# A change to a kernel

A Trainium2 kernel in raw Bass. Each change is traced through the code before it is run; then its result is given, and at the end why.

## The inputs

From the reference program:

~~~python
D_MODEL = 1024
BATCH = 1
SEQ = 256
DEPTH = 1
DEC_BATCH = 8
DEC_SEQ = 8
PAST_LEN = 1024
PAGE_SIZE = 128
GLA_HEADS = 4
GLA_DK = D_MODEL // 2 // GLA_HEADS
GLA_DV = D_MODEL // GLA_HEADS
GLA_LOWRANK = 16
GLA_GATE_NORM = 16.0
GLA_CHUNK = 16
MOBA_HEADS = 8
MOBA_HD = 64
MOBA_BLOCK = 256
MOBA_TOPK = 3
MOBA_QCHUNK = 16
ROPE_THETA = 10000.0
N_EXPERTS = 32
TOP_K = 4
D_FF = D_MODEL
SWIGLU_LIMIT = 7.0
SWIGLU_ALPHA = 1.702
MOE_BLOCK = 128
EPS = 1e-6
GLA_KW = GLA_HEADS * GLA_DK
GLA_VW = GLA_HEADS * GLA_DV
MOBA_W = MOBA_HEADS * MOBA_HD
IN_SPLITS = (GLA_KW, GLA_KW, GLA_VW, GLA_VW, GLA_LOWRANK, MOBA_W, MOBA_W, MOBA_W, D_MODEL, D_MODEL)
IN_WIDTH = 2 * GLA_KW + 2 * GLA_VW + GLA_LOWRANK + 3 * MOBA_W + 2 * D_MODEL
kernel_name = 'hybrid_gla_moba_moe_decode_step'
_drawn_inputs = setup_inputs
def setup_inputs(seed: int = 0) -> dict:
    key = jax.random.key(seed)
    ks = jax.random.split(key, 32)
    n_pages = PAST_LEN // PAGE_SIZE
    n_used = DEC_BATCH * n_pages
    n_pool = n_used + (n_used + 3) // 4
    def nrm(k, shape, scale):
        return jax.random.normal(k, shape, jnp.float32) * scale
    D = D_MODEL
    return {
        'x_prompt': nrm(ks[0], (BATCH, SEQ, D), 1.0),
        'x_sample': nrm(ks[1], (DEC_BATCH, DEC_SEQ, D), 1.0),
        'cache_k': nrm(ks[2], (DEPTH, n_pool, PAGE_SIZE, MOBA_HEADS, MOBA_HD), 1.0),
        'cache_v': nrm(ks[3], (DEPTH, n_pool, PAGE_SIZE, MOBA_HEADS, MOBA_HD), 1.0),
        'state_gla': nrm(ks[4], (DEPTH, DEC_BATCH, GLA_HEADS, GLA_DK, GLA_DV), 1.0),
        'page_table': jax.random.permutation(ks[5], n_pool)[:n_used].reshape(DEC_BATCH, n_pages).astype(jnp.int32),
        'c_prompt': nrm(ks[6], (BATCH, D), 1.0),
        'c_sample': nrm(ks[7], (DEC_BATCH, D), 1.0),
        'w_ada': nrm(ks[8], (DEPTH, D, 6 * D), D ** -0.5),
        'b_ada': nrm(ks[9], (DEPTH, 6 * D), 0.01),
        'g_norm1': 1.0 + nrm(ks[10], (DEPTH, D), 0.02),
        'w_in': nrm(ks[11], (DEPTH, D, IN_WIDTH), D ** -0.5),
        'w_gla_a2': nrm(ks[12], (DEPTH, GLA_LOWRANK, GLA_KW), GLA_LOWRANK ** -0.5),
        'b_gla_a2': nrm(ks[13], (DEPTH, GLA_KW), 0.1),
        'g_gla_head': 1.0 + nrm(ks[14], (DEPTH, GLA_DV), 0.02),
        'w_proj_gla': nrm(ks[15], (DEPTH, GLA_VW, D), GLA_VW ** -0.5),
        'w_proj_moba': nrm(ks[16], (DEPTH, MOBA_W, D), MOBA_W ** -0.5),
        'w_out': nrm(ks[17], (DEPTH, D, D), D ** -0.5),
        'g_norm2': 1.0 + nrm(ks[18], (DEPTH, D), 0.02),
        'w_router': nrm(ks[19], (DEPTH, D, N_EXPERTS), D ** -0.5),
        'b_router': nrm(ks[20], (DEPTH, N_EXPERTS), 0.01),
        'w_gate_up': nrm(ks[21], (DEPTH, N_EXPERTS, D, 2 * D_FF), D ** -0.5),
        'b_gate_up': nrm(ks[22], (DEPTH, N_EXPERTS, 2 * D_FF), 0.01),
        'w_down': nrm(ks[23], (DEPTH, N_EXPERTS, D_FF, D), D_FF ** -0.5),
        'b_down': nrm(ks[24], (DEPTH, N_EXPERTS, D), 0.01),
        'g_final': 1.0 + nrm(ks[25], (D,), 0.02),
    }
def setup_inputs(seed=0):
    import zlib
    import numpy as np
    out = dict(_drawn_inputs(seed))
    spreads = {}
    factors = {'g_norm1': 2.721,
     'g_gla_head': 3.607,
     'b_gate_up': 38.225,
     'b_down': 55.177,
     'g_final': 7.639,
     'g_norm2': 3.526,
     'b_router': 6.247}
    for name, (base, spread) in spreads.items():
        noise = np.random.default_rng([zlib.crc32(name.encode()), seed]).standard_normal(out[name].shape)
        drawn = base * np.exp(spread * noise) if base else spread * noise
        out[name] = __import__('jax').numpy.asarray(drawn.astype(out[name].dtype))
    for name, factor in factors.items():
        out[name] = (out[name] * factor).astype(out[name].dtype)
    return out
~~~

## The kernel

This version passes the check below. Parts that the changes do not touch are left out, as marked.

~~~python
from contextlib import ExitStack
import concourse.bass as bass
from concourse import mybir
F32 = mybir.dt.float32
I32 = mybir.dt.int32
U32 = mybir.dt.uint32
ACT = mybir.ActivationFunctionType
ALU = mybir.AluOpType
AX = mybir.AxisListType.X
P = 128
D = 1024
KD = D // P
NP_TOK, NB, LS = 256, 8, 8
NS_TOK = NB * LS
T = NP_TOK + NS_TOK
TILES = ((0, 128), (128, 128), (256, 64))
GH, DK, DV = 4, 128, 256
CH = 16
MH, HD = 8, 64
# ... lines 20 to 25 left out
LEVELS = (16, 32, 64)
CLAMP = 38.0 * GATE_NORM
EPS = 1e-6
NE, TOPK = 32, 4
BT = 64
# ... lines 31 to 37 stand in the diff
SLOT = 4096
RING = 6
PRE = 4
NMEM = 28248
# ... lines 42 to 45 left out
for _name, _n in (("ident", 128), ("ones", 128), ("gla_p", 512), ("gla_s", 64), ("rows_s", 8),
                  ("causal", 384), ("own", 512), ("cos", 96), ("sin", 96), ("before", 128), ("iota", 64), ("stack", 32),
                  ("tri", 16), ("scan", 320), ("row0", 64), ("half", 1)):
# ... lines 49 to 51 left out
def constants():
# ... lines 53 to 65 left out
    col = np.arange(64)[None, :]
    for b in range(NB):
        c["own"][:, 64 * b:64 * b + 64] = np.where((col // LS == b) & (col % LS <= r % LS), 0, NEG)
    half = HD // 2
    inv = (np.float32(1.0) / (np.float32(10000.0) ** (np.arange(half, dtype=np.float32) / np.float32(half)))).astype(np.float32)
    for t, (t0, n) in enumerate(TILES):
# ... lines 72 to 86 left out
class Steps:
    def __init__(self, engine, sem):
        self.engine, self.sem, self.fixed, self.local, self.loop, self.per = engine, sem, 0, 0, None, 0
    def link(self, ins):
        ins.then_inc(self.sem, 1)
        self.local += 1
        done = self.fixed + self.local
        self.engine.wait_ge(self.sem, done if self.loop is None else self.loop * self.per + done)
    def enter(self, loop, per):
        self.fixed, self.local, self.loop, self.per = self.fixed + self.local, 0, loop, per
    def leave(self, times):
        assert self.local == self.per, (self.local, self.per)
        self.fixed, self.local, self.loop = self.fixed + times * self.per, 0, None
def decoder_layer(nc, x_prompt, x_sample, cache_k, cache_v, state_gla, page_table, c_prompt, c_sample,
                  w_ada, b_ada, g_norm1, w_in, w_gla_a2, b_gla_a2, g_gla_head, w_proj_gla, w_proj_moba,
                  w_out, g_norm2, w_router, b_router, w_gate_up, b_gate_up, w_down, b_down, g_final, consts,
                  y_prompt, y_sample, k_prompt, v_prompt, gla_prompt, k_sample, v_sample, gla_sample):
    with ExitStack() as ctx:
        def sb(name, shape, dt=F32):
            return ctx.enter_context(nc.sbuf_tensor(name, shape, dt))
# ... lines 107 to 113 stand in the diff
        def part(base, at, *dims):
            n = 1
            for d in dims:
                n *= d
            v = base[:, at:at + n]
            if len(dims) == 2:
                v = v.rearrange("p (a b) -> p a b", b=dims[1])
            if len(dims) == 3:
                v = v.rearrange("p (a b c) -> p a b c", b=dims[1], c=dims[2])
            return v
        cst = mem[:, 0:NCST]
        def const(name):
            a, n = CST[name]
            return mem[:, a:a + n]
# ... lines 128 to 176 left out
        colC = part(mem, small + 104, 16)
        colD = part(mem, small + 120, 16)
        eps = part(mem, small + 136, 1)
# ... lines 180 to 198 left out
        m0 = o + 10752
        bias = [part(mem, m0, 3072), part(mem, m0 + 3072, 3072)]
        x_in = [part(mem, m0 + 6144, D), part(mem, m0 + 7168, D)]
        xeT = [part(mem, m0 + 8192, KD, BT), part(mem, m0 + 8704, KD, BT)]
        glu = part(mem, m0 + 9216, 512)
        lin = part(mem, m0 + 9728, 512)
        sig = part(mem, m0 + 10240, 512)
        act_m = part(mem, m0 + 10752, 512)
        actT = part(mem, m0 + 11264, 4, 2, BT)
        y_out = [part(mem, m0 + 11776, 512), part(mem, m0 + 12288, 512)]
        r0 = o + 5120
# ... lines 210 to 219 left out
        col = part(mem, r0 + 912, 3, NE)
        lg_f = part(mem, r0 + 1772, T)
        rtmp = part(mem, m0 + 9216, 3, TOPK, NE)
        row_k = part(mem, m0 + 9600, 3 * TOPK)
        col_k = part(mem, m0 + 9612, 3 * TOPK)
        row_oh = part(mem, m0 + 9624, 3 * TOPK, BT)
        col_oh = part(mem, m0 + 10392, 3 * TOPK, NCOL)
        asgf = part(mem, r0 + 1136, 3 * TOPK)
        gates = part(mem, r0 + 1148, 3, TOPK)
        gsum = part(mem, r0 + 1160, 3)
        xcmp = part(mem, r0 + 1164, NX, NE)
        gate_p = part(mem, o + 2560, D)
        gate_s = part(mem, o + 3584, D)
# ... lines 233 to 248 stand in the diff
        land = [sem(f"land{i}") for i in range(RING)]
        slot_used = sem("slot_used")
        s0_used = sem("s0_used")
        cst_in, vec_in, c_in, x_in_s, wsm_in, pt_in = (sem(n) for n in ("cst_in", "vec_in", "c_in", "x_land", "wsm_in", "pt_in"))
        dve_step, act_step, eps_sb = sem("dve_step"), sem("act_step"), sem("eps_sb")
        vecT_ps, vecT_sb, c_exp, c_silu, cT_ps, cT_sb = (sem(n) for n in ("vecT_ps", "vecT_sb", "c_exp", "c_silu", "cT_ps", "cT_sb"))
        xT_ps, xT_sb, sq_sb, ss_ps = (sem(n) for n in ("xT_ps", "xT_sb", "sq_sb", "ss_ps"))
        ada_ps, mod_rows, modT_ps, mod_done = (sem(n) for n in ("ada_ps", "mod_rows", "modT_ps", "mod_done"))
        hp_sb, h_done, hs_done, rms_sb = sem("hp_sb"), sem("h_done"), sem("hs_done"), sem("rms_sb")
        fm_ps, fm_sb, gr_sb, tm_ps, tm_sb = (sem(n) for n in ("fm_ps", "fm_sb", "gr_sb", "tm_ps", "tm_sb"))
        gla_d, gla_a, q128_sb = sem("gla_d"), sem("gla_a"), sem("q128_sb")
        kt_ps, kt_sb, km_sb, qm_sb, att_ps, att_sb, d_ps, s_new, o_part = (
            sem(n) for n in ("kt_ps", "kt_sb", "km_sb", "qm_sb", "att_ps", "att_sb", "d_ps", "s_new", "o_part"))
        o_sq, o_norm, ot_ps, ot_sb = (sem(n) for n in ("o_sq", "o_norm", "ot_ps", "ot_sb"))
        ms_ps, ms_max, ms_exp, mt_ps, mt_sb, mo_ps, mo_sb, mot_ps, mot_sb = (
            sem(n) for n in ("ms_ps", "ms_max", "ms_exp", "mt_ps", "mt_sb", "mo_ps", "mo_sb", "mot_ps", "mot_sb"))
        q_sb, kt2_ps, kt2_sb, cs_ps, cs_max, cs_exp, cp_ps, cp_a, cp_d, co_ps, co_sb, cot_ps, cot_sb = (
            sem(n) for n in ("q_sb", "kt2_ps", "kt2_sb", "cs_ps", "cs_max", "cs_exp", "cp_ps", "cp_a", "cp_d",
                             "co_ps", "co_sb", "cot_ps", "cot_sb"))
        pj_ps, pj_sb, sq2_sb, ss2_ps, rt_ps, h2t_ps, h2t_sb, h2_out = (
            sem(n) for n in ("pj_ps", "pj_sb", "sq2_sb", "ss2_ps", "rt_ps", "h2t_ps", "h2t_sb", "h2_out"))
        asg_in, lgf_ps, lgf_sb, picked, rank_ps, hot_sb, slots_ps, g_max, g_exp, ix_done, route_done = (
            sem(n) for n in ("asg_in", "lgf_ps", "lgf_sb", "picked", "rank_ps", "hot_sb", "slots_ps", "g_max", "g_exp",
                             "ix_done", "route_done"))
# ... lines 273 to 284 stand in the diff
        N_GQ, N_GK, N_TM, N_GR = 4, 5, (6, 8, 10, 12, 14), (16, 18)
        N_S0, N_BA, N_CACHE, N_PROJ = 21, 23, 27, 43
        N_PRE = 48
        w_in2 = w_in[0]
# ... lines 289 to 313 left out
        for half in range(2):
# ... lines 315 to 321 left out
        def wait_item(eng, n):
            eng.wait_ge(land[n % PRE], landed[n])
# ... lines 324 to 327 left out
        def _(sp):
# ... lines 329 to 395 left out
            def expert_slot(e, s):
                if s < PRE:
                    sp.dma_start(ring[:, s, :].rearrange("p (k n) -> p k n", k=2),
                                 w_gate_up[0, bass.ds(e, 1), 2 * P * s:2 * P * (s + 1), :].rearrange("o (k p) n -> p (o k) n", p=P)).then_inc(land[s], 16)
                else:
                    k = s - PRE
                    sp.dma_start(ring[:, s, :].rearrange("p (k n) -> p k n", k=4),
                                 w_down[0, bass.ds(e, 1), 4 * P * k:4 * P * (k + 1), :].rearrange("o (k p) n -> p (o k) n", p=P)).then_inc(land[s], 16)
            def expert_bias(e, par):
                sp.dma_start(bias[par][0:1, 0:2 * D], b_gate_up[0, bass.ds(e, 1), :]).then_inc(b_land[par], 16)
                sp.dma_start(bias[par][0:1, 2 * D:3 * D], b_down[0, bass.ds(e, 1), :]).then_inc(b_land[par], 16)
# ... lines 407 to 410 left out
            sp.dma_start(gfin, g_final.rearrange("(o d) -> o d", o=1).to_broadcast([P, D])).then_inc(gfin_in, 16)
            for t, (t0, n) in enumerate(TILES):
                sp.wait_ge(h2t_sb, 2 * t + 2)
                sp.dma_start(h2_rows[t0:t0 + n, :], h2_tok[0:n, t, :]).then_inc(h2_out, 16)
# ... lines 415 to 418 left out
            sp.wait_ge(zero_sb, 2)
# ... lines 420 to 434 left out
            with sp.If(n_extra > 0):
                with sp.Fori(0, NX) as i:
                    with sp.If(i < n_extra):
                        e = sp.value_load(eid[0:1, bass.ds(i, 1)], min_val=0, max_val=NE - 1)
                        sp.wait_ge(slot_used, (i + NE) * RING)
                        expert_bias(e, 0)
# ... lines 441 to 455 stand in the diff
            sp.wait_ge(v_out, 32)
            sp.wait_ge(gs_out, 16)
            sp.wait_ge(s0_used, 32)
        @block.tensor
        def _(pe):
            mm = nc.tensor.matmul
            def tr(out, in_, n=P):
                return nc.tensor.transpose(out, in_, ident[0:n, 0:n])
            pe.wait_ge(cst_in, 16)
            pe.wait_ge(vec_in, 80)
            tr(ps[:, 0, 0:NVEC], vraw[0:NVEC, :], NVEC).then_inc(vecT_ps, 1)
# ... lines 467 to 642 left out
            def prompt_scores(h):
# ... lines 644 to 646 left out
                bank = 2 + h % 2
# ... lines 648 to 656 left out
            def prompt_values(h):
# ... lines 658 to 660 left out
                bank, hs = 6 + h % 2, slice(h * HD, (h + 1) * HD)
# ... lines 662 to 797 left out
            for tt in range(3):
                nn, cols = TILES[tt][1], slice(NE * (tt + 1), 4 * NE)
# ... lines 800 to 804 left out
            pe.wait_ge(gate_x_sb, 1)
            for i in range(10):
                pe.wait_ge(h2t_sb, i + 3)
                for q in range(4):
                    m, cols = 4 * (i % 2) + q, slice(q * P, (q + 1) * P)
                    if i < 2:
                        last = mm(ps[:, (6 + i) % 4, cols], modT[:, 5, m, 0:1].to_broadcast([P, P]), ident, start=True, stop=True)
                    elif i < 4:
                        last = mm(ps[0:NS_TOK, (6 + i) % 4, cols], gate_x[:, m, :], ident, start=True, stop=True)
                    else:
                        t0, n = TILES[(i - 4) // 2]
                        last = tr(ps[0:n, (6 + i) % 4, cols], xT[:, m, t0:t0 + n])
                last.then_inc(h2t_ps, 1)
# ... lines 818 to 835 stand in the diff
                for s in range(PRE):
                    pe.wait_ge(land[s], weights + land0[s])
# ... lines 838 to 870 stand in the diff
                with pe.Fori(0, NX) as i:
# ... lines 872 to 881 stand in the diff
            act.wait_ge(c_in, 32)
            a.activation(cexp[0:9, :], craw[0:9, :], ACT.Exp, scale=-1.0).then_inc(c_exp, 1)
            for k in range(KD):
                act.wait_ge(xT_ps, k + 1)
                a.copy(xT[:, k, :], ps[:, 2 + k % 3, 0:T]).then_inc(xT_sb, 1)
# ... lines 887 to 889 left out
            a.activation(rstd, ps[:, 5, 0:T], ACT.Sqrt, scale=1.0 / D, bias=eps).then_inc(rms_sb, 1)
            def shifted(shift, before):
                for k in range(KD):
                    act.wait_ge(hp_sb, before + k + 1)
                    a.activation(hT[:, k, 0:NP_TOK], hT[:, k, 0:NP_TOK], ACT.Identity, bias=modT[:, shift, k, 0:1]).then_inc(h_done, 1)
            shifted(0, 0)
            for n in range(13):
                act.wait_ge(fm_ps, n + 1)
                bank = ps[:, n % 3, 0:T]
                if n == 0:
                    a.copy(gaT[0:16, :], bank[0:16, :]).then_inc(fm_sb, 1)
                elif n < 5:
                    a.copy(gqT[:, n - 1, :], bank).then_inc(fm_sb, 1)
                elif n < 9:
                    a.copy(gkT[:, n - 5, :], bank).then_inc(fm_sb, 1)
                else:
                    h = n - 9
                    a.activation(elT[:, h, :], bank, ACT.Identity, bias=vT[:, V_BA2 + h:V_BA2 + h + 1]).then_inc(fm_sb, 1)
# ... lines 908 to 910 left out
            a.activation(eqT, eqT, ACT.Ln, bias=1.0).then_inc(gla_a, 1)
            act.wait_ge(gla_d, 3)
            a.activation(ekT, eqT, ACT.Exp, scale=-1.0 / GATE_NORM).then_inc(act_step, 1)
            act.wait_ge(act_step, 2)
            a.activation(eqT, eqT, ACT.Exp, scale=1.0 / GATE_NORM).then_inc(act_step, 1)
            a.activation(e0T, bT, ACT.Exp, scale=1.0 / GATE_NORM).then_inc(gla_a, 1)
            act.wait_ge(gla_d, 4)
            a.activation(elT, elT, ACT.Exp, scale=1.0 / GATE_NORM).then_inc(gla_a, 1)
# ... lines 919 to 921 left out
            for n in range(21, 29):
                act.wait_ge(fm_ps, n + 1)
                which, p = divmod(n - 21, 4)
                a.copy((mqT, mkT)[which][:, p, :], ps[:, n % 3, 0:T]).then_inc(fm_sb, 1)
# ... lines 926 to 941 left out
            for h in range(MH):
# ... lines 943 to 949 left out
                for t, (c0, c1) in enumerate(((0, P), (P, 3 * P))):
                    last = a.activation(e[:, c0:c1], x[:, c0:c1], ACT.Exp, scale=HD ** -0.5, bias=colB[:, 2 * (h % 2) + t:2 * (h % 2) + t + 1],
                                        accum_out=colC[:, 2 * (h % 2) + t:2 * (h % 2) + t + 1])
# ... lines 953 to 961 left out
            def cache_keys(b):
                for jj in range(8):
                    act.wait_ge(kt2_ps, b * 8 + jj + 1)
                    f = jj % 2
                    a.copy(kTs[:, jj // 2, 512 * f:512 * f + 512], ps[:, jj % 4, :]).then_inc(kt2_sb, 1)
            def cache_exp(b):
# ... lines 968 to 975 left out
                a.copy(pto[0:NS_TOK, :], ps[0:NS_TOK, 2, 0:P]).then_inc(cp_a, 1)
# ... lines 977 to 982 left out
            a.activation(rstd, ps[:, 4, 0:T], ACT.Sqrt, scale=1.0 / D, bias=eps).then_inc(rms_sb, 1)
            shifted(3, KD)
            act.wait_ge(lgf_ps, 1)
            a.copy(lg_f, ps[:, 5, 0:T]).then_inc(lgf_sb, 1)
            for j in range(6):
# ... lines 988 to 990 left out
                a.copy(h2_tok[0:n, t, 512 * f:512 * f + 512], ps[0:n, j % 4, :]).then_inc(h2t_sb, 1)
            act.wait_ge(g_max, 1)
            for t, (t0, n) in enumerate(TILES):
                last = a.activation(gates[0:n, t, :], top[0:n, t, 0:TOPK], ACT.Exp, bias=colD[0:n, t:t + 1], accum_out=gsum[0:n, t:t + 1])
            last.then_inc(g_exp, 1)
            for i in range(10):
# ... lines 997 to 999 left out
                half = slice(512 * (i % 2), 512 * (i % 2) + 512)
                if i < 4:
                    n = P if i < 2 else NS_TOK
                    to = (gate_p if i < 2 else gate_s)[0:n, half]
                else:
# ... lines 1005 to 1055 stand in the diff
            st = Steps(dve, dve_step)
            link = st.link
            v.memset(eps, EPS).then_inc(eps_sb, 1)
            link(v.memset(scT, 0.0))
# ... lines 1060 to 1074 left out
            def modulation(g):
# ... lines 1076 to 1079 left out
                for j in range(4):
                    src = ps[:, 7, :].rearrange("p (c r) -> p c r", c=4)[:, :, 32 * j:32 * j + 9]
                    add = vT[:, V_BADA + 16 * g + 4 * j:V_BADA + 16 * g + 4 * j + 4, None].to_broadcast([P, 4, 9])
# ... lines 1083 to 1086 left out
            def modulated(shift):
# ... lines 1088 to 1090 left out
                v.tensor_tensor(hs, hs, modT[:, shift, :, 1:9, None].to_broadcast([P, KD, NB, LS]), ALU.add).then_inc(hs_done, 1)
# ... lines 1092 to 1125 left out
                        last = v.tensor_tensor_scan(bT[:, h, :], const("scan"), elT[:, h, :], 0.0, ALU.mult, ALU.add)
# ... lines 1127 to 1159 left out
            for n in range(15):
                c, t = divmod(n, 3)
                rows = TILES[t][1]
                dve.wait_ge(tm_ps, n + 1)
                bank = ps[0:rows, 3 + t, :]
                if t == 2:
# ... lines 1166 to 1168 left out
                    if c in (2, 3):
                        link(last)
                        bank = raw[0:rows, :]
# ... lines 1172 to 1226 left out
            def gated(t):
                t0, n = TILES[t]
# ... lines 1229 to 1302 left out
            def queries(b):
                for hh in range(2):
                    rows = slice(64 * hh, 64 * hh + 64)
# ... lines 1306 to 1339 left out
            def cache_out(b):
                dve.wait_ge(cot_ps, b + 1)
                for hh in range(2):
                    rows = slice(64 * hh, 64 * hh + 64)
# ... lines 1344 to 1346 left out
            def projected(n):
                which, m = divmod(n, KD)
                dve.wait_ge(pj_ps, n + 1)
                bank = ps[:, n % 4, 0:T]
# ... lines 1351 to 1406 left out
                    last = v.tensor_scalar(oh[:, t, k, :], const("iota")[:, 0:NE], topf[:, t, k:k + 1], None, ALU.is_equal)
# ... lines 1408 to 1424 left out
            link(v.scalar_tensor_tensor(xtra, xend, float(NE - 1), xtra, ALU.add, ALU.subtract))
            v.scalar_tensor_tensor(pos, nblk, float(-BT), pos, ALU.mult, ALU.add)
            link(v.tensor_tensor(cnt, const("iota")[:, 0:NE], xtra, ALU.subtract))
            link(v.tensor_tensor(col, col, cnt[:, None, :].to_broadcast([P, 3, NE]), ALU.mult))
            v.tensor_tensor(rtmp, oh, pos[:, :, None, :].to_broadcast([P, 3, TOPK, NE]), ALU.mult)
            link(v.tensor_tensor(col, col, nblk, ALU.add))
            v.tensor_reduce(row_k.rearrange("p (t k) -> p t k", k=TOPK), rtmp, AX, ALU.add)
            link(v.tensor_tensor(col, col, xtra[:, None, :].to_broadcast([P, 3, NE]), ALU.add))
            link(v.tensor_tensor(rtmp, oh, col[:, :, None, :].to_broadcast([P, 3, TOPK, NE]), ALU.mult))
            v.tensor_tensor(row_oh, row_k[:, :, None].to_broadcast([P, 3 * TOPK, BT]), const("iota")[:, None, :].to_broadcast([P, 3 * TOPK, BT]), ALU.is_equal)
# ... lines 1435 to 1447 stand in the diff
            link(v.tensor_scalar(cnt[0:1, 0:NX], cnt[0:1, 0:NX], float(NE - 1), None, ALU.min))
            link(v.tensor_copy(cnt[0:1, NX:NX + 1], xend[0:1, NE - 1:NE]))
            v.tensor_copy(eid[0:1, :], cnt[0:1, 0:NX + 1]).then_inc(route_done, 1)
            dve.wait_ge(g_exp, 1)
            for t, (t0, n) in enumerate(TILES):
                last = v.reciprocal(gsum[0:n, t:t + 1], gsum[0:n, t:t + 1])
            link(last)
# ... lines 1455 to 1497 stand in the diff
            g.iota(asg[:].rearrange("p (t k) -> p t k", k=TOPK), pattern=[[P * TOPK, 3], [1, TOPK]], base=-FREE, channel_multiplier=TOPK).then_inc(asg_in, 1)
            pool.wait_ge(pt_in, 16)
            def value_pages(b, par):
                n = N_CACHE + 2 * par + 1
                for j in range(NPAGES):
                    page = pool.value_load(ptab[0:1, bass.ds(b * NPAGES + j, 1)], min_val=0, max_val=cache_k.shape[1] - 1)
                    pool.dma_start(item(n)[:, j, :], v_pages[bass.ds(page, 1)].rearrange("o s n -> s (o n)")).then_inc(v_land[par], 16)
# ... lines 1505 to 1507 left out
            with pool.Fori(1, NB // 2) as i:
                for par in range(2):
                    b = i * 2 + par
                    pool.wait_ge(co_ps, b - 1)
                    pool.sem_inc(turns, 1)
                    value_pages(b, par)
            pool.wait_ge(pj_sb, 24)
            for par in range(2):
                g.memset(bias[par], 0.0).then_inc(zero_sb, 1)
            for par in range(2):
                g.memset(x_in[par], 0.0).then_inc(zero_sb, 1)
            pool.wait_ge(ix_done, 1)
            pool.wait_ge(h2_out, 48)
            pool.wait_ge(zero_sb, 4)
            def gather(par, col, turn):
                g.tensor_copy(tok_col[0:BT, par:par + 1], tok_ix[0:BT, bass.ds(col, 1)]).then_inc(ix_sb, 1)
                pool.wait_ge(ix_sb, turn)
                pool.sem_inc(turns, 1)
# ... lines 1526 to 1549 stand in the diff
            n_extra = pool.value_load(eid[0:1, NX:NX + 1], min_val=0, max_val=NX)
# ... lines 1551 to 1577 stand in the diff
_OUTS = [(1, 256, 1024), (8, 8, 1024), (1, 1, 256, 8, 64), (1, 1, 256, 8, 64), (1, 1, 4, 128, 256),
         (1, 8, 8, 8, 64), (1, 8, 8, 8, 64), (1, 8, 4, 128, 256)]
def kernel(**inputs):
    import numpy as np
# ... lines 1582 to 1586 left out
    args = [nc.dram_tensor(n, a.shape, mybir.dt.from_np(a.dtype), kind="ExternalInput").ap() for n, a in arrays.items()]
# ... lines 1588 to 1591 left out
~~~

## The check

Each version is built for the chip and then run in the instruction-level simulator with its race detector on. The run must end, and the outputs must be finite and agree with the reference within bounds. A version can fail by a data race, a semaphore race, a deadlock, NaN or inf, wrong values, a read of memory that it has not written, or a refusal by the build. The simulator fills memory that was never written with NaN and refuses most reads of bytes that still belong to an earlier tile.

## Change 1, to the kernel above

~~~diff
--- before.py
+++ after.py
@@ -31,7 +31,6 @@
 NX = 19
 NCOL = 52
 FREE = 4096
-TAIL = (2, 0, 1)
 LIMIT, ALPHA = 7.0, 1.702
 C_GQ, C_GK, C_GV, C_GR, C_GA = 0, 512, 1024, 2048, 3072
 C_MQ, C_MK, C_MV, C_BA, C_BB = 3088, 3600, 4112, 4624, 5648
@@ -107,7 +106,6 @@
         def sem(name):
             return ctx.enter_context(nc.semaphore(name))
         h2_rows = nc.dram_tensor("h2_rows", [T, D], F32, kind="Internal").ap()
-        y_rows = nc.dram_tensor("y_rows", [T * TOPK * 2, D // 2], F32, kind="Internal").ap()
         ring = sb("ring", [P, RING, SLOT])
         mem = sb("mem", [P, NMEM])
         late = ring[:, PRE:RING, :].rearrange("p a b -> p (a b)")
@@ -233,16 +231,19 @@
         gate_x = part(mem, m0 + 8192, KD, NS_TOK)
         x_res = h2_tok
         gfin = part(mem, g0 + 6144, D)
-        ysum = part(mem, m0, 3, D)
+        gate_sl = part(mem, r0 + 2100, NCOL)
+        slot_oh = part(mem, m0 + 11016, 3 * TOPK, NCOL)
+        spread = [part(mem, o, T), part(mem, o + T, T)]
+        y_gated = part(mem, o + 2 * T, D)
+        tok_row = const("scan")
         ssq = part(mem, r0 + 2092, 3)
         rinv = part(mem, r0 + 2095, 3)
         topi = sb("topi", [P, 3, 8], U32)
         asg = sb("asg", [P, 3 * TOPK], I32)
         slots = sb("slots", [P, NCOL], I32)
         tok_ix = sb("tok_ix", [P, NCOL], I32)
-        row_ix = sb("row_ix", [P, NCOL], I32)
+        tok_f = sb("tok_f", [P, NCOL])
         tok_col = sb("tok_col", [P, 2], I32)
-        row_col = sb("row_col", [P, 2], I32)
         eid = sb("eid", [P, NX + 1], I32)
         ptab = sb("ptab", [P, NB * NPAGES], I32)
         ps = ctx.enter_context(nc.psum_tensor("ps", [P, 8, 512], F32))
@@ -273,12 +274,13 @@
         v_land = [sem("v_land0"), sem("v_land1")]
         x_land = [sem("xg_land0"), sem("xg_land1")]
         b_land = [sem("b_land0"), sem("b_land1")]
-        y_sent = [sem("y_sent0"), sem("y_sent1")]
         ix_sb, xe_ps, xe_sb, glu_sb, sig_sb, act_sb, at_ps, at_sb, y_sb = (
             sem(n) for n in ("ix_sb", "xe_ps", "xe_sb", "glu_sb", "sig_sb", "act_sb", "at_ps", "at_sb", "y_sb"))
-        dve_moe, zero_sb, moe_done, y_free, gfin_in, gate_x_sb, dve_tail, pool_tail = (
-            sem(n) for n in ("dve_moe", "zero_sb", "moe_done", "y_free", "gfin_in", "gate_x_sb", "dve_tail", "pool_tail"))
-        y_in, y1_sb, x3_sb, rms3_sb, rinv_sb, out_sb = ([sem(f"{w}{t}") for t in range(3)] for w in ("y_in", "y1_sb", "x3_sb", "rms3_sb", "rinv_sb", "out_sb"))
+        dve_moe, zero_sb, gfin_in, gate_x_sb, hot2_sb, gsl_ps, gsl_sb = (
+            sem(n) for n in ("dve_moe", "zero_sb", "gfin_in", "gate_x_sb", "hot2_sb", "gsl_ps", "gsl_sb"))
+        spread_sb, comb_ps, gated_sb, sum_sb, last_ps, last_sb = (
+            sem(n) for n in ("spread_sb", "comb_ps", "gated_sb", "sum_sb", "last_ps", "last_sb"))
+        x3_sb, rms3_sb, rinv_sb, out_sb = ([sem(f"{w}{t}") for t in range(3)] for w in ("x3_sb", "rms3_sb", "rinv_sb", "out_sb"))
         turns = sem("turns")
         k_out, v_out, gs_out, y_stored = (sem(n) for n in ("k_out", "v_out", "gs_out", "y_stored"))
         N_ADA = [[0, 1, 2, 3], [7, 9, 11, 13], [15, 17, 19, 20]]
@@ -441,15 +443,11 @@
                         for s in range(RING):
                             expert_slot(e, s)
                     sp.nop()
-            sp.wait_ge(moe_done, 1)
-            for t in TAIL:
-                t0, n = TILES[t]
-                sp.dma_start(ring[0:n, t, :], y_rows[t0 * 8:(t0 + n) * 8, :].rearrange("(p a) d -> p (a d)", a=8)).then_inc(y_in[t], 16)
             for t in (0, 1, 2):
                 t0, n = TILES[t]
                 sp.wait_ge(out_sb[t], 1)
                 out = y_prompt[0, t0:t0 + n, :] if t < 2 else y_sample.rearrange("b l d -> (b l) d")
-                sp.dma_start(out, ysum[0:n, t, :]).then_inc(y_stored, 16)
+                sp.dma_start(out, x_res[0:n, t, :]).then_inc(y_stored, 16)
             sp.wait_ge(gfin_in, 16)
             sp.wait_ge(y_stored, 48)
             sp.wait_ge(k_out, 32)
@@ -818,18 +816,18 @@
             pe.wait_ge(hot_sb, 1)
             for j in range(3 * TOPK):
                 nn = TILES[j // TOPK][1]
-                last = mm(ps[0:BT, 7, 0:NCOL], row_oh[0:nn, j, :], col_oh[0:nn, j, :], start=j == 0, stop=j == 3 * TOPK - 1)
+                last = mm(ps[0:BT, 7, 0:NCOL], row_oh[0:nn, j, :], slot_oh[0:nn, j, :], start=j == 0, stop=j == 3 * TOPK - 1)
             last.then_inc(slots_ps, 1)
-            def xe_transposes(par, n, gathered):
+            def xe_transposes(par, gathered):
                 pe.wait_ge(x_land[par], gathered)
                 pe.sem_inc(turns, 1)
                 for k in range(KD):
-                    last = tr(ps[:, par, k * BT:(k + 1) * BT], x_in[par][0:BT, k * P:(k + 1) * P], BT)
+                    last = tr(ps[:, 0, k * BT:(k + 1) * BT], x_in[par][0:BT, k * P:(k + 1) * P], BT)
                 last.then_inc(xe_ps, 1)
             def gate_up_bias(par, biases):
                 pe.wait_ge(b_land[par], biases)
                 for q in range(4):
-                    out = ps[64 * (q % 2):64 * (q % 2) + 64, 2 + 2 * (q // 2) + par, :]
+                    out = ps[64 * (q % 2):64 * (q % 2) + 64, 2 + q // 2, :]
                     mm(out, const("row0"), bias[par][:, 512 * q:512 * q + 512], start=True, stop=False)
             def gate_up(par, n, weights):
                 pe.wait_ge(xe_sb, n + 1)
@@ -838,33 +836,81 @@
                     w = ring[:, s, :].rearrange("p (k n) -> p k n", k=2)
                     for k in range(2):
                         for q in range(4):
-                            out = ps[64 * (q % 2):64 * (q % 2) + 64, 2 + 2 * (q // 2) + par, :]
+                            out = ps[64 * (q % 2):64 * (q % 2) + 64, 2 + q // 2, :]
                             last = mm(out, xeT[par][:, 2 * s + k, :], w[:, k, 512 * q:512 * q + 512], start=False, stop=s == 3 and k == 1)
                     last.then_inc(slot_used, 1)
-            def down(par, n, weights):
+            def down(par, n, weights, copied):
                 pe.wait_ge(act_sb, n + 1)
                 for c in range(4):
-                    last = tr(ps[:, 6, c * P:(c + 1) * P], act_m[:, c * P:(c + 1) * P])
+                    last = tr(ps[:, 1, c * P:(c + 1) * P], act_m[:, c * P:(c + 1) * P])
                 last.then_inc(at_ps, 1)
+                pe.wait_ge(xe_sb, copied)
                 for f in range(2):
-                    mm(ps[64 * f:64 * f + 64, 7, :], const("row0"), bias[par][:, 2048 + 512 * f:2560 + 512 * f], start=True, stop=False)
+                    mm(ps[64 * f:64 * f + 64, 0, :], const("row0"), bias[par][:, 2048 + 512 * f:2560 + 512 * f], start=True, stop=False)
                 pe.wait_ge(at_sb, n + 1)
                 for s in range(2):
                     pe.wait_ge(land[PRE + s], weights)
                     w = ring[:, PRE + s, :].rearrange("p (k n) -> p k n", k=4)
                     for k in range(4):
                         for f in range(2):
-                            last = mm(ps[64 * f:64 * f + 64, 7, :], actT[:, k, s, :], w[:, k, 512 * f:512 * f + 512], start=False, stop=s == 1 and k == 3)
+                            last = mm(ps[64 * f:64 * f + 64, 0, :], actT[:, k, s, :], w[:, k, 512 * f:512 * f + 512], start=False, stop=s == 1 and k == 3)
                     last.then_inc(slot_used, 1)
+            def combine(par, t, bank, done):
+                t0, n = TILES[t]
+                for f in range(2):
+                    rows = slice(64 * f, 64 * f + 64)
+                    last = mm(ps[0:n, bank + f, :], spread[par][rows, t0:t0 + n], y_out[par][rows, :], start=True, stop=True)
+                last.then_inc(done, 1)
+            def expert(par, n, turn):
+                pe.wait_ge(y_sb, n)
+                xe_transposes(1 - par, turn * 16)
+                pe.wait_ge(spread_sb, n)
+                for t in range(2):
+                    pe.wait_ge(gated_sb, n * 3 + (t - 4))
+                    combine(1 - par, t, 4 + 2 * ((1 - par + t) % 2), comb_ps)
+                down(par, n, (n + 1) * 16, n + 2)
+                pe.wait_ge(gated_sb, n * 3 - 2)
+                pe.sem_inc(turns, 1)
+                combine(1 - par, 2, 4 + 2 * ((3 - par) % 2), comb_ps)
+                gate_up_bias(1 - par, turn * 32)
+                gate_up(1 - par, n + 1, (n + 2) * 16)
             pe.wait_ge(ix_done, 1)
             pe.wait_ge(h2t_sb, 16)
-            with pe.Fori(0, NE // 2) as i:
-                for par in range(2):
-                    n = i * 2 + par
-                    gate_up_bias(par, (i + 1) * 32)
-                    xe_transposes(par, n, (i + 1) * 16)
-                    gate_up(par, n, (n + 1) * 16)
-                    down(par, n, (n + 1) * 16)
+            gate_up_bias(0, 32)
+            pe.wait_ge(hot2_sb, 1)
+            for j in range(3 * TOPK):
+                nn = TILES[j // TOPK][1]
+                last = mm(ps[0:BT, 7, BT:BT + NCOL], row_oh[0:nn, j, :], col_oh[0:nn, j, :], start=j == 0, stop=j == 3 * TOPK - 1)
+            last.then_inc(gsl_ps, 1)
+            xe_transposes(0, 16)
+            gate_up(0, 0, 16)
+            xe_transposes(1, 16)
+            down(0, 0, 16, 2)
+            gate_up_bias(1, 32)
+            gate_up(1, 1, 32)
+            pe.wait_ge(y_sb, 1)
+            xe_transposes(0, 32)
+            pe.wait_ge(spread_sb, 1)
+            combine(0, 0, 4, comb_ps)
+            combine(0, 1, 6, comb_ps)
+            down(1, 1, 32, 3)
+            pe.wait_ge(gated_sb, 1)
+            combine(0, 2, 4, comb_ps)
+            gate_up_bias(0, 64)
+            gate_up(0, 2, 48)
+            with pe.Fori(0, NE // 2 - 2) as i:
+                expert(0, i * 2 + 2, i + 2)
+                expert(1, i * 2 + 3, i + 3)
+            expert(0, NE - 2, NE // 2)
+            n = NE - 1
+            pe.wait_ge(y_sb, n)
+            pe.wait_ge(spread_sb, n)
+            for t in range(2):
+                pe.wait_ge(gated_sb, 3 * n + t - 4)
+                combine(0, t, 4 + 2 * t, comb_ps)
+            down(1, n, (n + 1) * 16, n + 1)
+            pe.wait_ge(gated_sb, 3 * n - 2)
+            combine(0, 2, 4, comb_ps)
             pe.wait_ge(route_done, 1)
             n_extra = pe.value_load(eid[0:1, NX:NX + 1], min_val=0, max_val=NX)
             with pe.If(n_extra > 0):
@@ -872,10 +918,25 @@
                     with pe.If(i < n_extra):
                         n = i + NE
                         gate_up_bias(0, (i + (NE // 2 + 1)) * 32)
-                        xe_transposes(0, n, (i + (NE // 2 + 1)) * 16)
+                        pe.wait_ge(y_sb, n)
+                        xe_transposes(0, (i + (NE // 2 + 1)) * 16)
                         gate_up(0, n, (n + 1) * 16)
-                        down(0, n, (n + 1) * 16)
+                        down(0, n, (n + 1) * 16, n + 1)
+                        pe.wait_ge(y_sb, n + 1)
+                        pe.wait_ge(spread_sb, n + 1)
+                        pe.wait_ge(gated_sb, n * 3 - 3)
+                        combine(0, 0, 4, comb_ps)
+                        combine(0, 1, 6, comb_ps)
+                        pe.wait_ge(gated_sb, n * 3 - 2)
+                        pe.sem_inc(turns, 1)
+                        combine(0, 2, 4, comb_ps)
+                        pe.wait_ge(gated_sb, n * 3)
                     pe.nop()
+            pe.wait_ge(y_sb, NE)
+            pe.wait_ge(spread_sb, NE)
+            pe.wait_ge(gated_sb, 3 * (NE - 1))
+            for t in range(3):
+                combine(1, t, (4, 6, 2)[t], last_ps)
         @block.scalar
         def _(act):
             a = nc.scalar
@@ -1005,51 +1066,43 @@
                     n = TILES[(i - 4) // 2][1]
                     to = x_res[0:n, (i - 4) // 2, half]
                 a.copy(to, ps[0:n, (6 + i) % 4, :]).then_inc(h2t_sb, 1)
-            def expert(par, n):
+            def tokens_in(par, n):
                 act.wait_ge(xe_ps, n + 1)
-                a.copy(xeT[par], ps[:, par, :].rearrange("p (k n) -> p k n", n=BT)).then_inc(xe_sb, 1)
+                a.copy(xeT[par], ps[:, 0, :].rearrange("p (k n) -> p k n", n=BT)).then_inc(xe_sb, 1)
+            def sigmoid(n):
                 act.wait_ge(glu_sb, n + 1)
                 a.activation(sig, glu, ACT.Sigmoid, scale=ALPHA).then_inc(sig_sb, 1)
+            def act_rows(n):
                 act.wait_ge(at_ps, n + 1)
-                a.copy(actT, ps[:, 6, :].rearrange("p (c f n) -> p c f n", c=4, f=2)).then_inc(at_sb, 1)
-            with act.Fori(0, NE // 2) as i:
+                a.copy(actT, ps[:, 1, :].rearrange("p (c f n) -> p c f n", c=4, f=2)).then_inc(at_sb, 1)
+            tokens_in(0, 0)
+            with act.Fori(0, NE // 2 - 1) as i:
                 for par in range(2):
-                    expert(par, i * 2 + par)
+                    n = i * 2 + par
+                    sigmoid(n)
+                    tokens_in(1 - par, n + 1)
+                    act_rows(n)
+            sigmoid(NE - 2)
+            tokens_in(1, NE - 1)
+            act_rows(NE - 2)
+            sigmoid(NE - 1)
+            act_rows(NE - 1)
             act.wait_ge(route_done, 1)
             n_extra = act.value_load(eid[0:1, NX:NX + 1], min_val=0, max_val=NX)
             with act.If(n_extra > 0):
                 with act.Fori(0, NX) as i:
                     with act.If(i < n_extra):
-                        expert(0, i + NE)
+                        tokens_in(0, i + NE)
+                        sigmoid(i + NE)
+                        act_rows(i + NE)
                     act.nop()
-            for t in TAIL:
-                n = TILES[t][1]
-                act.wait_ge(y_in[t], 16)
-                for k in (range(TOPK) if t == 2 else (1,)):
-                    yk = ring[0:n, t, D * k:D * (k + 1)]
-                    a.activation(yk, yk, ACT.Copy, scale=gates[0:n, t, k:k + 1]).then_inc(y1_sb[t], 1)
-            for t in (0, 2, 1):
+            a.activation(colC[:, 0:1], eps, ACT.Sqrt)
+            for t in range(3):
                 n = TILES[t][1]
                 act.wait_ge(x3_sb[t], 1)
-                a.activation(ring[0:n, 3 + t, 0:D], ysum[0:n, t, :], ACT.Square, accum_out=ssq[0:n, t:t + 1]).then_inc(rms3_sb[t], 1)
+                a.activation(ring[0:n, 3 + t, 0:D], x_res[0:n, t, :], ACT.Square, accum_out=ssq[0:n, t:t + 1]).then_inc(rms3_sb[t], 1)
                 act.wait_ge(rms3_sb[t], 1)
                 a.activation(ssq[0:n, t:t + 1], ssq[0:n, t:t + 1], ACT.Sqrt, scale=1.0 / D, bias=eps[0:n]).then_inc(rms3_sb[t], 1)
-            act.wait_ge(rinv_sb[2], 1)
-            a.activation(ring[0:NS_TOK, 2, 0:D], ysum[0:NS_TOK, 2, :], ACT.Copy, scale=rinv[0:NS_TOK, 2:3]).then_inc(rms3_sb[2], 1)
-        def combined(v, eng, link, t):
-            n = TILES[t][1]
-            eng.wait_ge(y_in[t], 16)
-            eng.wait_ge(y1_sb[t], 1)
-            y = ring[0:n, t, :].rearrange("p (k d) -> p k d", k=TOPK)
-            acc = ysum[0:n, t, :]
-            link(v.scalar_tensor_tensor(acc, y[:, 0, :], gates[0:n, t, 0:1], y[:, 1, :], ALU.mult, ALU.add))
-            for k in range(2, TOPK):
-                link(v.scalar_tensor_tensor(acc, y[:, k, :], gates[0:n, t, k:k + 1], acc, ALU.mult, ALU.add))
-            link(v.tensor_tensor(acc, acc, gate_p[0:n, :], ALU.mult))
-            v.tensor_tensor(acc, acc, x_res[0:n, t, :], ALU.add).then_inc(x3_sb[t], 1)
-        def final_norm(v, t):
-            n = TILES[t][1]
-            v.scalar_tensor_tensor(ysum[0:n, t, :], ysum[0:n, t, :], rinv[0:n, t:t + 1], gfin[0:n, :], ALU.mult, ALU.mult).then_inc(out_sb[t], 1)
         @block.vector
         def _(dve):
             v = nc.vector
@@ -1435,13 +1488,16 @@
             link(v.tensor_reduce(col_k.rearrange("p (t k) -> p t k", k=TOPK), rtmp, AX, ALU.add))
             link(v.tensor_tensor(col_oh, col_k[:, :, None].to_broadcast([P, 3 * TOPK, NCOL]),
                                  const("iota")[:, None, 0:NCOL].to_broadcast([P, 3 * TOPK, NCOL]), ALU.is_equal))
-            v.tensor_tensor(col_oh, col_oh, asgf[:, :, None].to_broadcast([P, 3 * TOPK, NCOL]), ALU.mult).then_inc(hot_sb, 1)
+            v.tensor_tensor(slot_oh, col_oh, asgf[:, :, None].to_broadcast([P, 3 * TOPK, NCOL]), ALU.mult).then_inc(hot_sb, 1)
             dve.wait_ge(slots_ps, 1)
             for half in range(2):
                 last = v.tensor_scalar(slots[BT * half:BT * half + BT, :], ps[0:BT, 7, 0:NCOL], float(FREE), None, ALU.add)
             link(last)
-            v.tensor_scalar(tok_ix[0:BT, :], slots[0:BT, :], 2, None, ALU.logical_shift_right)
-            v.tensor_scalar(row_ix[:], slots[:], 2.0, const("half"), ALU.mult, ALU.add).then_inc(ix_done, 1)
+            v.tensor_scalar(tok_ix[:], slots[:], 2, None, ALU.logical_shift_right).then_inc(ix_done, 1)
+            dve.wait_ge(ix_done, 1)
+            v.tensor_copy(tok_f[:], tok_ix[:])
+            for b in range(T // 64):
+                v.tensor_scalar(tok_row[:, 64 * b:64 * b + 64], const("iota"), 64.0 * b, None, ALU.add)
             link(v.tensor_tensor(xcmp[0:1], xend[0:1, None, :].to_broadcast([1, NX, NE]),
                                  const("iota")[0:1, 0:NX, None].to_broadcast([1, NX, NE]), ALU.is_le))
             link(v.tensor_reduce(cnt[0:1, 0:NX], xcmp[0:1], AX, ALU.add))
@@ -1455,43 +1511,94 @@
             for t, (t0, n) in enumerate(TILES):
                 last = v.tensor_scalar(gates[0:n, t, :], gates[0:n, t, :], gsum[0:n, t:t + 1], None, ALU.mult)
             link(last)
-            def expert(par, n):
+            for t0, t1, n in ((0, 2, P), (2, 3, NS_TOK)):
+                js = slice(TOPK * t0, TOPK * t1)
+                g = gates[0:n, t0:t1, :].rearrange("p t k -> p (t k)")[:, :, None].to_broadcast([n, TOPK * (t1 - t0), NCOL])
+                last = v.tensor_tensor(col_oh[0:n, js, :], col_oh[0:n, js, :], g, ALU.mult)
+            last.then_inc(hot2_sb, 1)
+            def activated(n):
                 dve.wait_ge(slot_used, n * RING + PRE)
-                v.tensor_scalar(glu, ps[:, 2 + par, :], LIMIT, None, ALU.min).then_inc(glu_sb, 1)
-                v.tensor_scalar(lin, ps[:, 4 + par, :], LIMIT, -LIMIT, ALU.min, ALU.max).then_inc(dve_moe, 1)
+                v.tensor_scalar(glu, ps[:, 2, :], LIMIT, None, ALU.min).then_inc(glu_sb, 1)
+                v.tensor_scalar(lin, ps[:, 3, :], LIMIT, -LIMIT, ALU.min, ALU.max).then_inc(dve_moe, 1)
                 dve.wait_ge(dve_moe, n * 2 + 1)
                 dve.wait_ge(glu_sb, n + 1)
                 v.scalar_tensor_tensor(lin, lin, 1.0, glu, ALU.add, ALU.mult).then_inc(dve_moe, 1)
                 dve.wait_ge(dve_moe, n * 2 + 2)
                 dve.wait_ge(sig_sb, n + 1)
                 v.tensor_tensor(act_m, lin, sig, ALU.mult).then_inc(act_sb, 1)
+            def expert_rows(par, n):
                 dve.wait_ge(slot_used, n * RING + RING)
-                dve.wait_ge(y_free, n + 1)
-                v.tensor_copy(y_out[par], ps[:, 7, :]).then_inc(y_sb, 1)
-            with dve.Fori(0, NE // 2) as i:
+                v.tensor_copy(y_out[par], ps[:, 0, :]).then_inc(y_sb, 1)
+                v.tensor_scalar(spread[par], tok_row, tok_f[:, bass.ds(n, 1)], gate_sl[:, bass.ds(n, 1)], ALU.is_equal, ALU.mult).then_inc(spread_sb, 1)
+            def summed(t, bank):
+                n = TILES[t][1]
+                g = (gate_s if t == 2 else gate_p)[0:n, :]
+                return (v.tensor_tensor(y_gated[0:n, :].rearrange("p (f d) -> p f d", f=2), ps[0:n, bank:bank + 2, :],
+                                        g.rearrange("p (f d) -> p f d", f=2), ALU.mult),
+                        lambda: v.tensor_tensor(x_res[0:n, t, :], x_res[0:n, t, :], y_gated[0:n, :], ALU.add))
+            def add_rows(t, bank, tiles):
+                dve.wait_ge(comb_ps, tiles + 1)
+                dve.wait_ge(sum_sb, tiles)
+                first, second = summed(t, bank)
+                first.then_inc(gated_sb, 1)
+                dve.wait_ge(gated_sb, tiles + 1)
+                second().then_inc(sum_sb, 1)
+            activated(0)
+            dve.wait_ge(gsl_ps, 1)
+            for half in range(2):
+                last = v.tensor_copy(gate_sl[BT * half:BT * half + BT, :], ps[0:BT, 7, BT:BT + NCOL])
+            last.then_inc(gsl_sb, 1)
+            dve.wait_ge(gsl_sb, 1)
+            expert_rows(0, 0)
+            activated(1)
+            dve.wait_ge(comb_ps, 1)
+            first, second = summed(0, 4)
+            first.then_inc(gated_sb, 1)
+            dve.wait_ge(gated_sb, 1)
+            second().then_inc(sum_sb, 1)
+            add_rows(1, 6, 1)
+            expert_rows(1, 1)
+            add_rows(2, 4, 2)
+            with dve.Fori(0, NE // 2 - 1) as i:
                 for par in range(2):
-                    expert(par, i * 2 + par)
+                    n = i * 2 + (2 + par)
+                    activated(n)
+                    add_rows(0, 6 - 2 * par, n * 3 - 3)
+                    add_rows(1, 4 + 2 * par, n * 3 - 2)
+                    dve.wait_ge(comb_ps, n * 3 - 3)
+                    expert_rows(par, n)
+                    add_rows(2, 6 - 2 * par, n * 3 - 1)
+            dve.wait_ge(sum_sb, 3 * (NE - 1))
             dve.wait_ge(route_done, 1)
             n_extra = dve.value_load(eid[0:1, NX:NX + 1], min_val=0, max_val=NX)
             with dve.If(n_extra > 0):
                 with dve.Fori(0, NX) as i:
                     with dve.If(i < n_extra):
-                        expert(0, i + NE)
+                        n = i + NE
+                        activated(n)
+                        dve.wait_ge(comb_ps, n * 3 - 3)
+                        expert_rows(0, n)
+                        add_rows(0, 4, n * 3 - 3)
+                        add_rows(1, 6, n * 3 - 2)
+                        add_rows(2, 4, n * 3 - 1)
+                        dve.wait_ge(sum_sb, n * 3)
+                        dve.sem_inc(turns, 1)
                     dve.nop()
             dve.wait_ge(gfin_in, 16)
-            st = Steps(dve, dve_tail)
-            def row_rms(t):
+            for t in range(3):
+                dve.wait_ge(last_ps, t + 1)
+                if t:
+                    dve.wait_ge(x3_sb[t - 1], 1)
+                first, second = summed(t, (4, 6, 2)[t])
+                first.then_inc(last_sb, 1)
+                dve.wait_ge(last_sb, t + 1)
+                second().then_inc(x3_sb[t], 1)
+            for t in range(3):
+                n = TILES[t][1]
                 dve.wait_ge(rms3_sb[t], 2)
-                n = TILES[t][1]
                 v.reciprocal(rinv[0:n, t:t + 1], ssq[0:n, t:t + 1]).then_inc(rinv_sb[t], 1)
                 dve.wait_ge(rinv_sb[t], 1)
-            combined(v, dve, st.link, 0)
-            combined(v, dve, st.link, 1)
-            row_rms(0)
-            final_norm(v, 0)
-            row_rms(2)
-            row_rms(1)
-            final_norm(v, 1)
+                v.scalar_tensor_tensor(x_res[0:n, t, :], x_res[0:n, t, :], rinv[0:n, t:t + 1], gfin[0:n, :], ALU.mult, ALU.mult).then_inc(out_sb[t], 1)
         @block.gpsimd
         def _(pool):
             g = nc.gpsimd
@@ -1526,24 +1633,13 @@
                 pool.indirect_dma_start(out=x_in[par][0:BT, :], out_offset=None, in_=h2_rows,
                                         in_offset=bass.IndirectOffsetOnAxis(ap=tok_col[0:BT, par:par + 1], axis=0),
                                         bounds_check=T - 1, oob_is_err=False).then_inc(x_land[par], 16)
-            def scatter(par, col, turn):
-                g.tensor_copy(row_col[:, par:par + 1], row_ix[:, bass.ds(col, 1)]).then_inc(ix_sb, 1)
-                pool.wait_ge(ix_sb, turn)
-                pool.sem_inc(turns, 1)
-                pool.indirect_dma_start(out=y_rows, out_offset=bass.IndirectOffsetOnAxis(ap=row_col[:, par:par + 1], axis=0),
-                                        in_=y_out[par], in_offset=None, bounds_check=T * TOPK * 2 - 1, oob_is_err=False).then_inc(y_sent[par], 16)
-            pool.sem_inc(y_free, 2)
             gather(0, 0, 1)
             gather(1, 1, 2)
             with pool.Fori(0, NE // 2) as i:
                 for par in range(2):
                     n = i * 2 + par
-                    pool.wait_ge(y_sb, n + 1)
-                    scatter(par, n, n * 2 + 3)
                     pool.wait_ge(xe_ps, n + 1)
-                    gather(par, n + 2, n * 2 + 4)
-                    pool.wait_ge(y_sent[par], (i + 1) * 16)
-                    pool.sem_inc(y_free, 1)
+                    gather(par, n + 2, n + 3)
             pool.wait_ge(x_land[0], 16 * (NE // 2 + 1))
             pool.wait_ge(x_land[1], 16 * (NE // 2 + 1))
             pool.wait_ge(route_done, 1)
@@ -1551,27 +1647,10 @@
             with pool.If(n_extra > 0):
                 with pool.Fori(0, NX) as i:
                     with pool.If(i < n_extra):
-                        pool.wait_ge(y_sb, i + NE + 1)
-                        scatter(0, i + NE, i * 2 + 2 * NE + 3)
-                        gather(0, i + NE + 1, i * 2 + 2 * NE + 4)
-                        pool.wait_ge(y_sent[0], (i + (NE // 2 + 1)) * 16)
-                        pool.sem_inc(y_free, 1)
+                        pool.wait_ge(xe_ps, i + NE + 1)
+                        gather(0, i + NE + 1, i + NE + 3)
                         pool.wait_ge(x_land[0], (i + (NE // 2 + 2)) * 16)
                     pool.nop()
-            pool.nop().then_inc(moe_done, 1)
-            pool.wait_ge(g_exp, 1)
-            pool.wait_ge(gfin_in, 16)
-            link = Steps(pool, pool_tail).link
-            n = NS_TOK
-            y = ring[0:n, 2, :].rearrange("p (k d) -> p k d", k=TOPK)
-            acc = ysum[0:n, 2, :]
-            for k in range(1, TOPK):
-                pool.wait_ge(y1_sb[2], k + 1)
-                link(g.tensor_tensor(acc, y[:, 0, :] if k == 1 else acc, y[:, k, :], ALU.add))
-            link(g.tensor_tensor(acc, acc, gate_s[0:n, :], ALU.mult))
-            g.tensor_tensor(acc, acc, x_res[0:n, 2, :], ALU.add).then_inc(x3_sb[2], 1)
-            pool.wait_ge(rms3_sb[2], 3)
-            g.tensor_tensor(acc, y[:, 0, :], gfin[0:n, :], ALU.mult).then_inc(out_sb[2], 1)
 _INS = ['x_prompt', 'x_sample', 'cache_k', 'cache_v', 'state_gla', 'page_table', 'c_prompt', 'c_sample',
         'w_ada', 'b_ada', 'g_norm1', 'w_in', 'w_gla_a2', 'b_gla_a2', 'g_gla_head', 'w_proj_gla', 'w_proj_moba',
         'w_out', 'g_norm2', 'w_router', 'b_router', 'w_gate_up', 'b_gate_up', 'w_down', 'b_down', 'g_final']
~~~

### Trace

1. Hunks in order.
 - Constants, DRAM: `TAIL` and `y_rows` go.
 - Buffers: `ysum`, `row_ix`, `row_col` go. New are `gate_sl` (r0+2100, 52 wide), `slot_oh` (m0+11016, 624 wide), `spread` (o, o+320), `y_gated` (o+640, 1024 wide), `tok_row` (over `scan`) and `tok_f`.
 - Semaphores: 12 removed, 9 added.
 - SP: the tail loads go, and `x_res` is stored.
 - PE: `slot_oh` feeds the slots matmul; transposes use bank 0, gate/up 2 and 3, `act_m` transposes 1, down 0, combine 4 to 7. The expert loop is software-pipelined.
 - ACT: the token copy is moved ahead; the tail runs on `x_res`.
 - DVE: `tok_f`, `tok_row`, gated `col_oh`, `expert_rows`, `add_rows`, a new tail.
 - Pool: scatter and tail go; gathers remain.

2. Space. `row_ix` (208 B) and `row_col` (8 B) leave; `tok_f` (208 B) arrives. The named tensors sum to 98304 + 112992 + 96 + 48 + 3*208 + 8 + 80 + 256 = 212408 B, below about 208 KiB; the change does not enlarge it.

3. Slot math. An empty slot sums to 0, so `slots` = 4096 and `>> 2` gives 1024. The gather drops it by `bounds_check=T - 1`, and `tok_row` (0..319, five copies of a 64-wide iota plus 64b) never equals 1024, so its spread row is 0. Stale rows of `x_in` are finite after the memset. `tok_ix[:]` now covers 128 partitions, and `slots` is written on both halves, so `tok_f` is defined everywhere.

4. Does gating `col_oh` disturb the slots matmul? That matmul now reads `slot_oh`, so no. The gates are written before `link(last)`. The gsl matmul waits `hot2_sb`, uses bank 7 columns 64:116, and starts after `ix_done`, which follows the DVE read of columns 0:52.

5. Overlaps in scratch. `glu` (m0+9216..9728) overlaps `row_oh` (from m0+9624), which gsl reads. `activated(0)` waits `slot_used` 4, raised by gate_up matmuls issued after gsl; matmuls complete in program order, as the Trainium skill's TensorE page states. The same wait covers `sig` and `act_m` over `col_oh`. `slot_oh` lies over `act_m` and `actT`, written only after `slots_ps` and later PE work.

6. `spread` and `y_gated` occupy o..o+1664; `gate_p` starts at o+2560. The earlier owner is in left-out lines. The last printed PE reads of `xT` precede `h2t_sb` 16, which PE passes before gsl, and DVE first writes spread after `gsl_ps`. The owner of r0+2100 is also unseen. The range ends well before m0, and `lg_f`, `ssq` and `rinv` end at r0+2098.

7. PE start. Expert 0 transposes into bank 0, and `gate_up` waits `xe_sb` 1. Then expert 1's transposes refill bank 0. `down(0,0,16,2)` waits `xe_sb` 2 before writing bank 0. ACT order is `sigmoid(0)`, `tokens_in(1,1)`, `act_rows(0)`; all are fed, as PE issued the transposes before down. `pe.wait_ge(y_sb, 1)` guards the next write of bank 0.

8. Banks 2 and 3: `gate_up_bias(1,32)` follows down's wait on `act_sb` 1, and `act_m` is computed after both clamps have read the banks. Bank 1: transposes of n+1 follow the wait `at_sb` n+1.

9. Combine banks. Number tiles g = 3e+t, with bank 4+2(g%2). The wait needed is gated ≥ g-1. Prelude: g=0,1 need none; g=2 waits 1. For n=2, expert 1: g=3 waits `n*3 + (t-4)` = 2 in bank 6; g=4 waits 3 in bank 4; g=5 waits 4 in bank 6. For n=3, g=6 is in bank 4, waits 5. DVE at n=2 reads `6-2*par`=6, then 4, then 6; at n=3, 4, 6, 4. They agree.

10. Middle and last. `expert(1,3,3)` waits `x_land[0]` 48 and `b_land[0]` 96, both the third landing for expert 4. The loop covers n=2..29; `expert(0,30,16)` waits `x_land[1]` 256, `b_land[1]` 512 and weights 512. The n=31 section: g=90 waits 89 in bank 4, g=91 waits 90 in bank 6, g=92 waits 91 in bank 4. `down(1,31,512,32)` needs `xe_sb` 32; ACT gives exactly 32. DVE runs n=2..31 and finishes with `sum_sb` 93.

11. Could DVE and PE wait on each other? At n, DVE runs activated, then tiles 0 and 1 of n-1, then waits down(n). PE issues combine 0 and 1, down(n), then combine 2 on gated 3n-2, which the DVE add for tile 0 supplies before it needs down. No cycle.

12. Reuse of `y_out[par]` and `spread[par]` by expert n needs n-2's three combines done: `comb_ps` 3n-3 is exactly that. Reads wait `y_sb` and `spread_sb`. `y_gated` is reused only after `sum_sb`. The chain through `comb_ps` also includes PE's `h2t_sb` 16, so `x_res` and the gates are written before the first add.

13. Row tiles. Combine contracts 64 rows at partitions 0 or 64, and f=0 and f=1 go to different banks, so row tiles do not share a bank.

14. Extras. For n=32: bias wait 17*32, `x_land[0]` 17*16, gated 93, then 94, then 96; DVE counts 93, 94, 95 and sums to 96. Parity 0 is used, leaving expert 31's `y_out[1]`. Pool turn: two gathers plus 32 give 34, and extras ask i+35. The highest column is 51, inside 52.

15. Removed pool waits: in the main loop `y_sb` and `y_sent` served only the scatter. `xe_ps` n+1 still guards `x_in` and `tok_col`.

16. Tail. Banks 4, 6 and 2 follow gated 93 and act_sb 32. `x3_sb[t-1]` guards `y_gated`. ACT squares `x_res` into ring slots 3 to 5, after PE's last ring reads through `last_ps`. DVE scales after `rms3_sb` 2; SP waits `out_sb`. Expert 31 enters only here, once.

17. Legality. `tensor_scalar` takes two fp32 [P,1] pointers, the same dtype as required, but at register-held columns. The skill does not say whether that form builds; nothing printed refuses it. `summed` has one PSUM input over two banks, a legal read.

18. Weighing. No printed line yields a fault. The riskiest new access is the rewrite of `y_out`/`spread` against PE's combines, closed by `dve.wait_ge(comb_ps, n * 3 - 3)`. What remains open is the unseen owners of o and r0+2100, and the register-held scalar pointers. The forecast is a pass.

Verdict before the run: it passes the check (chance of passing: 80 in 100).

### Result

The version passed the check. It also gave the right result on a Trainium2 chip.

## Why change 1 passed

A near version failed with a data race:

~~~text
RaceCondition: Single-core race (core 0)
WRITE(mem) without proper synchronization with prior op READ(mem) which is PE instruction #1859, but this WRITE is only synchronized with PE instructions through #1858.
Prior Instruction I-2944 :  PE Matmult wait:S[hot2_sb]>=1 out=[dt.float32@ps_set+3648:[[4096, 64], [1, 52]]] in=[dt.float32@mem_set+23697:[[28248, 128], [1, 52]], dt.float32@mem_set+22929:[[28248, 128], [1, 64]]] start_tensor_calc=True stop_tensor_calc=False tile_size=(128, 64) tile_position=(0, 0) 
[cut]
~~~

From that version to this one:

~~~diff
--- before.py
+++ after.py
@@ -871,4 +871,5 @@
                 down(par, n, (n + 1) * 16, n + 2)
                 pe.wait_ge(gated_sb, n * 3 - 2)
+                pe.sem_inc(turns, 1)
                 combine(1 - par, 2, 4 + 2 * ((3 - par) % 2), comb_ps)
                 gate_up_bias(1 - par, turn * 32)
@@ -877,6 +878,4 @@
             pe.wait_ge(h2t_sb, 16)
             gate_up_bias(0, 32)
-            xe_transposes(0, 16)
-            gate_up(0, 0, 16)
             pe.wait_ge(hot2_sb, 1)
             for j in range(3 * TOPK):
@@ -884,5 +883,6 @@
                 last = mm(ps[0:BT, 7, BT:BT + NCOL], row_oh[0:nn, j, :], col_oh[0:nn, j, :], start=j == 0, stop=j == 3 * TOPK - 1)
             last.then_inc(gsl_ps, 1)
-            pe.wait_ge(xe_sb, 1)
+            xe_transposes(0, 16)
+            gate_up(0, 0, 16)
             xe_transposes(1, 16)
             down(0, 0, 16, 2)
@@ -929,4 +929,5 @@
                         combine(0, 1, 6, comb_ps)
                         pe.wait_ge(gated_sb, n * 3 - 2)
+                        pe.sem_inc(turns, 1)
                         combine(0, 2, 4, comb_ps)
                         pe.wait_ge(gated_sb, n * 3)
@@ -1582,13 +1583,14 @@
                         add_rows(2, 4, n * 3 - 1)
                         dve.wait_ge(sum_sb, n * 3)
+                        dve.sem_inc(turns, 1)
                     dve.nop()
             dve.wait_ge(gfin_in, 16)
             for t in range(3):
                 dve.wait_ge(last_ps, t + 1)
+                if t:
+                    dve.wait_ge(x3_sb[t - 1], 1)
                 first, second = summed(t, (4, 6, 2)[t])
                 first.then_inc(last_sb, 1)
                 dve.wait_ge(last_sb, t + 1)
-                if t:
-                    dve.wait_ge(x3_sb[t - 1], 1)
                 second().then_inc(x3_sb[t], 1)
             for t in range(3):
~~~

The most fragile place is the second routing matmul group. It still reads `row_oh` (m0+9624 on) and `col_oh` (m0+10392 on) while expert 0 is about to use the same scratch: `glu` covers m0+9216..9728, and `lin`, `sig` and `act_m` follow it. `activated(0)` starts on `dve.wait_ge(slot_used, n * RING + PRE)`, that is 4, raised by `gate_up(0, 0, 16)`. Here `gate_up` is issued after `last.then_inc(gsl_ps, 1)`. PE matmuls complete in program order (Trainium skill, TensorE page), so `slot_used` 4 covers those reads.

The near version issued `xe_transposes(0, 16)` and `gate_up(0, 0, 16)` first. Its message names the group's first matmul: output 3648 = 7*512+64, operands at 22929 and 23697, 768 apart like `row_oh` and `col_oh`. Hence m0 = 13305. The late write was synchronized only through PE #1858, one short of that #1859. The writer is not named. Likely it is DVE's `glu`, columns 22521..23033, over `row_oh` at 22929.

The deciding rule comes from the code and the message: a semaphore raised before a read does not cover that read. The old kernel had no second routing group; its only group fed `ix_done`, which PE awaited before any expert.

The trace in hindsight. Step 5 decided it: it found the `glu`/`row_oh` overlap and the issue order that closes it. Step 18 nevertheless ranked the `y_out`/`spread` rewrite as riskiest. In the steady loop its quoted wait is already implied by `add_rows(1, ...)`, which waits `comb_ps` 3n-1.

One false step: step 1, "combine 4 to 7"; the last group uses `(4, 6, 2)[t]`, so banks 2 and 3 as well, as step 16 has it in part.

Steps 6 and 17 left doubts: the unseen owners of o and r0+2100, and scalar pointers at register-held columns. The check passed and the chip gave the right result, so the build accepts the pointers and no fault showed from the owners. Whether the run took any extra blocks is not shown.

To carry over. When late matmuls still read scratch that the next phase overwrites, check that the semaphore releasing the first overwrite covers those reads, for example because it is raised by the last of those matmuls or by a PE matmul issued after them; one raised before them does not.
